# A change to a kernel

A Trainium2 kernel in Tile for eight cores. Each change is traced through the code before it is run; then its result is given, and at the end why.

## The inputs

From the reference program:

~~~python
D_MODEL = 1024
BATCH = 1
SEQ = 256
DEPTH = 2
CHUNK = 64
Q_BLOCK = 128
HEAD_DIM = 64
N_HEADS_DIFF = 4
N_HEADS_SB = 4
N_HEADS_FOX = 4
DIFF_VDIM = 2 * HEAD_DIM
WIDTH_DIFF = N_HEADS_DIFF * DIFF_VDIM
WIDTH_SB = N_HEADS_SB * HEAD_DIM
WIDTH_FOX = N_HEADS_FOX * HEAD_DIM
N_BRANCH = 3
ROPE_THETA = 10000.0
N_EXPERTS = 8
TOP_K = 2
D_FF = 3584
ALPHA = (2 * DEPTH) ** 0.25
BETA = (8 * DEPTH) ** -0.25
N_DENSE = (DEPTH + 1) // 2
N_MOE = DEPTH // 2
SPLIT_SIZES = (
    N_HEADS_DIFF * 2 * HEAD_DIM,
    N_HEADS_DIFF * 2 * HEAD_DIM,
    WIDTH_DIFF,
    WIDTH_SB, WIDTH_SB, WIDTH_SB,
    WIDTH_FOX, WIDTH_FOX, WIDTH_FOX,
    N_HEADS_FOX,
    N_BRANCH * D_MODEL,
)
N_IN = sum(SPLIT_SIZES)
kernel_name = "hybrid_diff_stickbreak_fox_moe_deepnorm"
~~~

The reference program's inputs, by name, type and shape, before any split over the cores:

~~~text
x: bfloat16 [1, 256, 1024]
ln_in_g: bfloat16 [1024]
ln_in_b: bfloat16 [1024]
w_in: bfloat16 [2, 1024, 6148]
b_forget: bfloat16 [2, 4]
lam_q1: bfloat16 [2, 64]
lam_k1: bfloat16 [2, 64]
lam_q2: bfloat16 [2, 64]
lam_k2: bfloat16 [2, 64]
diff_norm_g: bfloat16 [2, 128]
w_up_diff: bfloat16 [2, 512, 1024]
w_up_sb: bfloat16 [2, 256, 1024]
w_up_fox: bfloat16 [2, 256, 1024]
w_out: bfloat16 [2, 1024, 1024]
ln_mix_g: bfloat16 [2, 1024]
ln_mix_b: bfloat16 [2, 1024]
ln_ffn_g: bfloat16 [2, 1024]
ln_ffn_b: bfloat16 [2, 1024]
w_gate_dense: bfloat16 [1, 1024, 3584]
w_up_dense: bfloat16 [1, 1024, 3584]
w_down_dense: bfloat16 [1, 3584, 1024]
w_router: bfloat16 [1, 1024, 8]
b_router: bfloat16 [1, 8]
w_gate_moe: bfloat16 [1, 8, 1024, 3584]
w_up_moe: bfloat16 [1, 8, 1024, 3584]
w_down_moe: bfloat16 [1, 8, 3584, 1024]
~~~

## The kernel

This version passes the check below. Parts that the changes do not touch are left out, as marked.

~~~python
import math
import numpy as np
import concourse.bass as bass
from concourse import mybir
S = 256
D = 1024
DFF = 3584
FFC = DFF // 8
NIN = 6148
ALPHA = 4.0 ** 0.25
AF = mybir.ActivationFunctionType
AL = mybir.AluOpType
AX = mybir.AxisListType
GROUPS = [list(range(8))]
# ... lines 15 to 68 left out
def kernel(tc, ins, outs):
    nc = tc.nc
    bf = mybir.dt.bfloat16
# ... lines 72 to 86 left out
    with ExitStack() as st:
        big = st.enter_context(tc.sbuf_pool(name="big", bufs=1))
        act = st.enter_context(tc.sbuf_pool(name="act", bufs=1))
        pp = st.enter_context(tc.psum_pool(name="pp", bufs=7))
        pw_ = st.enter_context(tc.psum_pool(name="pwarm", bufs=1))
        stm = ExitStack()
        mix = stm.enter_context(tc.sbuf_pool(name="mix", bufs=1))
        con = wrk = mix
        def bank(dt=f32, n=512):
            return pp.tile([128, n], dt, tag="bank", name="bank")
        def ld(out, in_, after=None, eng=None):
            d = (eng or nc.sync).dma_start(out=out, in_=in_)
            if after is not None:
                tc.add_manual_dep(d.ins, after.ins.name, mybir.DependencyInfo(mybir.DependencyClass.Sync, mybir.DependencyReason.DATA), reason="pace")
            return d
        sched = st.enter_context(tc.manual_schedule(engines={mybir.EngineType.SP}))
        nc.scalar.preload_act_table_set("natural_log_exp_and_others")
        xa = con.tile([128, 2, D], bf, tag="oall", name="xa")
        xsrc = ins["x"][0].rearrange("(t p) f -> t p f", p=128)
        ld(out=xa[:, 0, :], in_=xsrc[0])
        ld(out=xa[:, 1, :], in_=xsrc[1], eng=nc.scalar)
        idt = act.tile([128, 128], bf, name="idt")
# ... lines 109 to 117 stand in the diff
        ld(out=prow0[8:16, :], in_=ins["ln_in_b"][:].rearrange("(c f) -> c f", f=128), eng=nc.scalar)
        WQ = 385
        KB = 1024
        OFF_DN = 90 * KB
        def load_qkv(l, after=None):
            w = mix.tile([128, 8, WQ], bf, tag="wqkv", name=f"wqkv{l}")
            wi = ins["w_in"][l]
            for i, (bd, bs) in enumerate(((0, 1536), (64, 2304), (512, 1792), (576, 2560), (1024, 2048), (1088, 2816))):
                off = h64 + hd64 + sf * (bs - bd) + bd
                ld(out=w[:, :, 64 * i : 64 * i + 64], in_=wi[:, bass.ds(off, 64)].rearrange("(k p) f -> p k f", p=128), after=after)
            ld(out=w[:, :, 384:385], in_=wi[:, bass.ds(head + 3072, 1)].rearrange("(k p) f -> p k f", p=128), after=after)
            return w
        def load_gates(l, after=None):
            w = mix.tile([128, 8, 384], bf, tag="wgt", name=f"wgt{l}")
            for b in range(3):
                ld(out=w[:, :, b * 128 : b * 128 + 128],
                   in_=ins["w_in"][l][:, bass.ds(pid * 128 + (3076 + b * 1024), 128)].rearrange("(k p) f -> p k f", p=128), after=after)
            return w
        def load_mix(l, after=None):
            wu = con.tile([128, 8, 128], bf, tag="wu", name=f"wu{l}")
            ld(out=wu[:, 0:4, :], in_=ins["w_up_diff"][l].rearrange("(h p) f -> p h f", p=128), after=after)
            ld(out=wu[0:64, 4:8, :], in_=ins["w_up_sb"][l].rearrange("(h p) f -> p h f", p=64), after=after)
            ld(out=wu[64:128, 4:8, :], in_=ins["w_up_fox"][l].rearrange("(h p) f -> p h f", p=64), after=after)
            wo = con.tile([128, D], bf, tag="wo", name=f"wo{l}")
            ld(out=wo[:], in_=ins["w_out"][l], after=after)
            return wu, wo
        wq = [load_qkv(0), None]
        ld(out=xt[:], in_=ins["x"][0, bass.ds(pid * 32, 32), :])
        cf = con.tile([128, 644], f32, name="cf")
        ld(out=cf[:], in_=d_cf[bass.ds(sf, 1), :, :].rearrange("o p f -> p (o f)"))
        cb = con.tile([128, 384], bf, name="cb")
        ld(out=cb[:], in_=d_cb[bass.ds(sf, 1), :, :].rearrange("o p f -> p (o f)"))
        cg = con.tile([128, 384], f32, name="cg")
        ld(out=cg[:], in_=d_cg[:, :])
        sel, nsel, srms = cf[:, 640:641], cf[:, 641:642], cf[:, 642:643]
# ... lines 153 to 171 stand in the diff
        lsel = con.tile([2, 256], f32, name="lsel")
        ld(out=lsel[:], in_=d_ls[:, :])
        r = 0
        for nm, n in (("ln_mix_g", 2), ("ln_mix_b", 2), ("ln_ffn_g", 2), ("ln_ffn_b", 2)):
# ... lines 176 to 188 stand in the diff
        ones1 = act.tile([1, 128], bf, name="ones1")
        nc.vector.memset(ones1[:], 1.0)
        onesv = con.tile([128, 128], bf, name="onesv")
        nc.vector.memset(onesv[:], 1.0 / 128)
        eps5 = act.tile([128, 1], f32, name="eps5")
        nc.vector.memset(eps5[:], 1e-5)
        eps6 = con.tile([128, 1], f32, name="eps6")
        nc.vector.memset(eps6[:], 1e-6)
        prm0 = act.tile([128, 16], f32, name="prm0")
        pt0 = bank(bf, 1024)
        nc.tensor.transpose(pt0[:, 0:16], prow0[:], ident[0:16, 0:16])
        nc.vector.tensor_copy(prm0[:], pt0[:, 0:16])
        st6 = con.tile([128, 2, 2, 6], f32, name="st6")
        mv = con.tile([128, 2, 2], f32, name="mv")
# ... lines 203 to 209 stand in the diff
            nc.vector.bn_aggr(mv[:, t, :], st6[:, t, :, :])
            nc.scalar.activation(lnx[:, t : t + 1], mv[:, t, 1:2], AF.Ln, bias=eps5[:])
            nc.scalar.activation(rsx[:, t : t + 1], lnx[:, t : t + 1], AF.Exp, scale=-0.5)
            nc.vector.tensor_scalar(out=xn[:, t, :], in0=xa[:, t, :], scalar1=mv[:, t, 0:1], scalar2=rsx[:, t : t + 1], op0=AL.subtract, op1=AL.mult)
        for i in range(2):
            b = bank(bf, 1024)
            for c in range(4):
                for t in range(2):
                    nc.tensor.transpose(b[:, c * 256 + t * 128 : c * 256 + t * 128 + 128], xn[:, t, (4 * i + c) * 128 : (4 * i + c) * 128 + 128], ident)
# ... lines 219 to 308 stand in the diff
            pt = bank(bf, 1024)
            nc.tensor.transpose(pt[:, 0:66], prow[0:66, :], ident[0:66, 0:66])
            nc.vector.tensor_copy(prm[:, 16:82], pt[:, 0:66])
            nc.vector.tensor_copy(prm[:, 0:16], prm0[:])
            lp = con.tile([2, 2, 64], f32, name="lp")
            nc.vector.tensor_tensor(out=lp[:], in0=lamt[:, 0::2, :], in1=lamt[:, 1::2, :], op=AL.mult)
            ls2 = con.tile([2, 2], f32, name="ls2")
            nc.vector.tensor_reduce(ls2[:], lp[:], axis=AX.X, op=AL.add)
# ... lines 317 to 319 left out
            nc.vector.tensor_tensor(out=ldif[:], in0=le2[:, 1:2], in1=le2[:, 0:1], op=AL.subtract)
            plam = bank()
            for l in range(2):
                li = 0.8 - 0.6 * math.exp(-0.3 * l)
                nc.tensor.matmul(plam[:, l : l + 1], lsel[:, l * 128 : l * 128 + 128], ldif[:], start=True, stop=True)
                nc.vector.tensor_scalar(out=nlam[:, l : l + 1], in0=plam[:, l : l + 1], scalar1=-li, scalar2=sel, op0=AL.add, op1=AL.mult)
                nc.vector.tensor_scalar(out=nlam[:, l : l + 1], in0=nlam[:, l : l + 1], scalar1=nsel, scalar2=None, op0=AL.add)
                nc.vector.tensor_scalar(out=gdn[:, l : l + 1], in0=prm[:, 80 + l : 81 + l], scalar1=1.0 - li, scalar2=sel, op0=AL.mult, op1=AL.mult)
                nc.vector.tensor_scalar(out=gdn[:, l : l + 1], in0=gdn[:, l : l + 1], scalar1=nsel, scalar2=None, op0=AL.add)
        res0 = act.tile([128, 8, 32], f32, tag="res", name="res")
        def input_residual():
            parameters()
# ... lines 332 to 340 stand in the diff
                a = None
                for c in range(8):
# ... lines 343 to 355 stand in the diff
            for i, src in enumerate((pq, pk)):
                qc = wrk.tile([128, 256], bf, name=f"qc{i}")
                qs = wrk.tile([128, 256], bf, name=f"qs{i}")
                nc.vector.tensor_tensor(out=qc[:], in0=src[:, 0:256], in1=cf[:, 0:256], op=AL.mult)
                nc.vector.tensor_tensor(out=qs[:], in0=src[:, 0:256], in1=cf[:, 256:512], op=AL.mult)
                rope.append((qc, qs))
            for i, (qc, qs) in enumerate(rope):
                b = bank()
                nc.tensor.matmul(b[:, 0:256], ident, qc[:], start=True, stop=False)
                nc.tensor.matmul(b[:, 0:256], cb[:, 256:384], qs[:], start=False, stop=True)
                if i == 0:
                    nc.scalar.activation(qr[:, 0:256], b[:, 0:256], AF.Copy, scale=0.125)
                else:
                    nc.vector.tensor_copy(qr[:, 256:512], b[:, 0:256])
# ... lines 370 to 376 stand in the diff
            nc.scalar.activation(fa[:], fp, AF.Abs)
            fe = wrk.tile([128, 2], f32, name="fe")
            nc.scalar.activation(fe[:], fa[:], AF.Exp, scale=-1.0)
            fl = wrk.tile([128, 2], f32, name="fl")
            nc.scalar.activation(fl[:], fe[:], AF.Ln, bias=1.0)
            lf = wrk.tile([128, 2], f32, name="lf")
            nc.vector.scalar_tensor_tensor(out=lf[:], in0=fp, scalar=0.0, in1=fl[:], op0=AL.min, op1=AL.subtract)
            lfb = wrk.tile([128, 2, 128], f32, name="lfb")
            nc.gpsimd.tensor_scalar(out=lfb[:], in0=lf[:].unsqueeze(2).to_broadcast([128, 2, 128]), scalar1=nsel, scalar2=None, op0=AL.mult)
            vp = pv[:].rearrange("p (t f) -> p t f", t=2)
            v0 = wrk.tile([128, 2, 128], bf, name="v0")
            nc.scalar.activation(v0[:], vp[:, :, 0:128], AF.Copy, scale=sel)
            v1 = wrk.tile([128, 2, 128], bf, name="v1")
            nc.vector.tensor_tensor(out=v1[:], in0=vp[:, :, 0:128], in1=cf[:, 512:640].unsqueeze(1).to_broadcast([128, 2, 128]), op=AL.mult)
            va = vat[l]
            nc.vector.tensor_scalar(out=va[:, :, 0:64], in0=vp[:, :, 0:64], scalar1=nsel, scalar2=None, op0=AL.mult)
            mm = nc.tensor.matmul
            kw = dict(skip_group_check=True)
            psb = bank()
            mm(psb[:, 0:128], ident, cb[:, 128:256], start=True, stop=False, **kw)
            mm(psb[:, 256:384], ident, cb[:, 128:256], start=False, stop=False, **kw)
            mm(psb[:, 0:256], k[0:64, 0:128], q[0:64, :], start=False, stop=False, **kw)
            mm(psb[:, 256:384], k[0:64, 128:256], q[0:64, 128:256], start=False, stop=False, **kw)
            ss = []
            for m in range(2):
                b = bank()
                r = slice(64 * m, 64 * m + 64)
                mm(b[:, 0:128], ident, cb[:, 0:128], start=True, stop=False, **kw)
# ... lines 405 to 435 left out
            for m in range(2):
# ... lines 437 to 442 left out
                for qi in range(2):
                    nc.vector.tensor_scalar(out=dg[:, m, qi, :], in0=ident, scalar1=rs[:, m, qi : qi + 1], scalar2=None, op0=AL.mult)
            for m in range(2):
                pT = bank()
                for i, qi in enumerate((0, 1, 1)):
                    mm(pT[:, 128 * i : 128 * i + 128], pr[:, m, 128 * i : 128 * i + 128], dg[:, m, qi, :], start=True, stop=True, **kw)
                if m == 0:
                    nc.vector.tensor_copy(wT[:, m, :], pT[:, 0:384])
                else:
                    nc.scalar.copy(wT[:, m, :], pT[:, 0:384])
            terms = [(va, sat), (v0, wT[:, 0, :]), (v1, wT[:, 1, :])]
            first = True
            for vv, ww in terms:
                for kb, wl, ol, n in ((0, 0, 0, 256), (1, 256, 128, 128)):
                    mm(po[:, ol : ol + n], vv[:, kb, :], ww[:, wl : wl + n], start=first, stop=vv is v1, **kw)
                    first = False
            osq = wrk.tile([128, 256], bf, name="osq")
            nc.scalar.activation(osq[:], po[:, 0:256], AF.Square)
            pms = bank()
            mm(pms[:, 0:256], onesv[:], osq[:], start=True, stop=True)
            lms = wrk.tile([128, 256], f32, name="lms")
            nc.scalar.activation(lms[:], pms[:, 0:256], AF.Ln, bias=eps6[:])
            rms = wrk.tile([128, 256], f32, name="rms")
            ex = nc.scalar.activation(rms[:], lms[:], AF.Exp, scale=srms)
            osend = mix.tile([128, 256], bf, tag="osend", name="osend")
            a = nc.vector.scalar_tensor_tensor(out=osend[:], in0=po[:, 0:256], scalar=gdn[:, l : l + 1], in1=rms[:], op0=AL.mult, op1=AL.mult)
            if h_up:
                h_up(a)
            gate(2)
# ... lines 472 to 478 stand in the diff
            th = wrk.tile([128, 3, 256], f32, tag="th", bufs=1, name="th")
            g0 = nc.scalar.activation(th[:, 0:2, :].rearrange("p b t -> p (b t)"), pg[0][:], AF.Tanh, scale=0.5)
            nc.scalar.activation(th[:, 2, :], pg[1][:, 0:256], AF.Tanh, scale=0.5)
            ctx.__exit__(None, None, None)
            pu = [bank(), bank()]
            mg = wrk.tile([128, 256], bf, name="mg")
            mt = wrk.tile([128, 2, 3, 128], f32, tag="mt", bufs=1, name="mt")
            ma = wrk.tile([128, 2, 128], f32, name="ma")
            bks = [bank() for _ in range(4)]
            for t in range(2):
                r = slice(t * 128, t * 128 + 128)
                for h in range(4):
                    mm(pu[0][:, t * 256 : t * 256 + 128], wu[:, h, :], oall[:, h, r], start=h == 0, stop=h == 3, **kw)
                for h in range(4):
                    mm(pu[0][:, t * 256 + 128 : t * 256 + 256], wu[0:64, 4 + h, :], oall[0:64, 4 + h, r], start=h == 0, stop=h == 3, **kw)
                for h in range(4):
                    mm(pu[1][:, t * 128 : t * 128 + 128], wu[64:128, 4 + h, :], oall[64:128, 4 + h, r], start=h == 0, stop=h == 3, **kw)
            for t in range(2):
                r = slice(t * 128, t * 128 + 128)
                nc.vector.scalar_tensor_tensor(out=mt[:, t, 0:2, :], in0=th[:, 0:2, r], scalar=1.0, in1=pu[0][:, t * 256 : t * 256 + 256].rearrange("p (b t) -> p b t", b=2), op0=AL.add, op1=AL.mult)
                nc.vector.scalar_tensor_tensor(out=mt[:, t, 2, :], in0=th[:, 2, r], scalar=1.0, in1=pu[1][:, t * 128 : t * 128 + 128], op0=AL.add, op1=AL.mult)
                nc.vector.tensor_tensor(out=ma[:, t, :], in0=mt[:, t, 0, :], in1=mt[:, t, 1, :], op=AL.add)
                nc.vector.tensor_tensor(out=mg[:, r], in0=ma[:, t, :], in1=mt[:, t, 2, :], op=AL.add)
            for t in range(2):
# ... lines 503 to 512 stand in the diff
            for _ in range(min(n, len(moe_q))):
                nm, j, i = moe_q.pop(0)
                if (nm, j) not in wme:
                    wme[nm, j] = big.tile([128, 8, 512], bf, offset=8 * KB * len(wme), name=f"{nm}{j}")
                ld(out=wme[nm, j][:, :, i * 256 : i * 256 + 256], in_=ins[nm][0, 0, :, j * 512 + i * 256 : j * 512 + i * 256 + 256].rearrange("(k p) f -> p k f", p=128), after=a)
        def window(n, *first):
            def hook(a):
                for f in first:
                    f(a)
                moe_load(n, a)
            return hook
        def load_qkv1(a):
            wq[1] = load_qkv(1, a)
        def load_mix1(a):
            wg[1] = load_gates(1, a)
            wmix[1] = load_mix(1, a)
# ... lines 529 to 587 stand in the diff
        nc.tensor.matmul(ppos[:, 1:2], tb[:, 128:256], selb[:, 0:1], start=False, stop=True, skip_group_check=True)
        pos = moe.tile([128, 2], f32, name="pos")
        nc.vector.tensor_copy(pos[:], ppos[:, 0:2])
        so = moe.tile([128, 2, 256], bf, name="so")
        for t in range(2):
            nc.vector.tensor_scalar(out=so[:, t, :], in0=tb[:, 256:512], scalar1=pos[:, t : t + 1], scalar2=sel[:, t : t + 1], op0=AL.is_equal, op1=AL.mult)
        ws = moe.tile([128, 2], f32, name="ws")
        nc.vector.tensor_tensor(out=ws[:], in0=mx8[:, :, 0], in1=mx8[:, :, 1], op=AL.add)
        wd = moe.tile([128, 2], f32, name="wd")
        nc.vector.scalar_tensor_tensor(out=wd[:], in0=ws[:], scalar=-0.5, in1=le[:], op0=AL.mult, op1=AL.add)
        wt = moe.tile([128, 2], f32, name="wt")
        nc.scalar.activation(wt[:], wd[:], AF.Tanh)
        wv = moe.tile([128, 2], f32, name="wv")
        nc.vector.tensor_scalar(out=wv[:], in0=wt[:], scalar1=0.5, scalar2=0.5, op0=AL.mult, op1=AL.add)
        whl = moe.tile([128, 2, 2], bf, name="whl")
        nc.vector.tensor_copy(whl[:, :, 0], wv[:])
        nc.vector.tensor_tensor(out=whl[:, :, 1], in0=wv[:], in1=whl[:, :, 0], op=AL.subtract)
        def expert(s0):
            hg = moe.tile([128, 8, 128], bf, name=f"hg{s0}", tag="hgy")
            for i in range(2):
                b = bank()
                for j in range(4):
                    c = 4 * i + j
                    for t in range(2):
                        nc.tensor.matmul(b[:, j * 128 : j * 128 + 128], ht[:, t, c * 128 : c * 128 + 128], so[:, t, s0 : s0 + 128], start=t == 0, stop=t == 1)
                if i == 0:
                    nc.vector.tensor_copy(hg[:, 0:4, :].rearrange("p c s -> p (c s)"), b[:])
                else:
                    nc.scalar.copy(hg[:, 4:8, :].rearrange("p c s -> p (c s)"), b[:])
            pws = bank()
            for t in range(2):
                nc.tensor.matmul(pws[:, 0:2], so[:, t, s0 : s0 + 128], whl[:, t, :], start=t == 0, stop=t == 1)
            wsl = moe.tile([128, 1], f32, name=f"wsl{s0}", tag="wsl")
            nc.vector.tensor_reduce(wsl[:], pws[:, 0:2], axis=AX.X, op=AL.add)
            pst = bank(bf, 1024)
            for t in range(2):
                nc.tensor.transpose(pst[:, t * 128 : t * 128 + 128], so[:, t, s0 : s0 + 128], ident)
            sT = moe.tile([128, 256], bf, name=f"sT{s0}", tag="sT")
            nc.vector.tensor_copy(sT[:], pst[:, 0:256])
            aM = moe.tile([128, 28, 128], bf, name=f"aM{s0}", tag="aM")
            for j in range(7):
                bg, bu = bank(), bank()
                for nm, b in (("w_gate_moe", bg), ("w_up_moe", bu)):
# ... lines 631 to 666 stand in the diff
~~~

## The check

Each version is built for the chip and then run in the instruction-level simulator with its race detector on. The run must end, and the outputs must be finite and agree with the reference within bounds. A version can fail by a data race, a semaphore race, a deadlock, NaN or inf, wrong values, a read of memory that it has not written, or a refusal by the build. The simulator fills memory that was never written with NaN and refuses most reads of bytes that still belong to an earlier tile. Tile gives a tile its slot at its first write; tiles of one tag take their slots in the order in which the code first writes them, while other ready work may be reordered; a deadlock over slots is found when the kernel is built.

## Change 1, to the kernel above

~~~diff
--- before.py
+++ after.py
@@ -109,9 +109,16 @@
         ld(out=idt[:], in_=d_id[:, :])
         ident = idt[:]
         xt = con.tile([32, D], bf, tag="sg", name="xt")
+        wtile = act.tile([128, 512], bf, name="wtile")
+        nc.vector.memset(wtile[:], 0.5)
+        wbank = pw_.tile([128, 512], f32, name="wbank")
         onest = act.tile([128, 128], bf, name="onest")
         nc.vector.memset(onest[:], 1.0 / 1024)
         onesm = onest[:]
+        def warm(n, cols=512):
+            for _ in range(n):
+                tc.keep_in_program_order(nc.tensor.matmul(wbank[:, 0:cols], onesm, wtile[:, 0:cols], start=True, stop=True))
+        warm(13)
         prow = con.tile([82, 128], bf, name="prow")
         prow0 = con.tile([16, 128], bf, name="prow0")
         ld(out=prow0[0:8, :], in_=ins["ln_in_g"][:].rearrange("(c f) -> c f", f=128), eng=nc.scalar)
@@ -153,19 +160,8 @@
         vat = [con.tile([128, 2, 128], bf, name=f"vat{l}") for l in range(2)]
         for l in range(2):
             nc.gpsimd.memset(vat[l][:], 0.0)
-        wtile = act.tile([128, 512], bf, name="wtile")
-        nc.vector.memset(wtile[:], 0.5)
-        wbank = pw_.tile([128, 512], f32, name="wbank")
-        def warm(n, cols=512):
-            for _ in range(n):
-                tc.keep_in_program_order(nc.tensor.matmul(wbank[:, 0:cols], onesm, wtile[:, 0:cols], start=True, stop=True))
         bfg = con.tile([1, 2], bf, name="bfg")
         ld(out=bfg[:], in_=ins["b_forget"][:, bass.ds(head, 1)].rearrange("l o -> o l"))
-        wg = [load_gates(0), None]
-        wmix = [load_mix(0), None]
-        wdg = big.tile([128, 8, FFC], bf, offset=OFF_DN, name="wdg")
-        wdu = big.tile([128, 8, FFC], bf, offset=OFF_DN + 7 * KB, name="wdu")
-        wdd = big.tile([112, 4, D], bf, offset=OFF_DN + 14 * KB, name="wdd")
         lamt = con.tile([2, 4, 64], bf, name="lamt")
         for i, nm in enumerate(("lam_q1", "lam_k1", "lam_q2", "lam_k2")):
             ld(out=lamt[:, i, :], in_=ins[nm][:, :])
@@ -176,13 +172,18 @@
             ld(out=prow[r : r + 8 * n, :], in_=ins[nm][:, :].rearrange("l (c f) -> (l c) f", f=128))
             r += 8 * n
         ld(out=prow[64:66, :], in_=ins["diff_norm_g"][:, :])
+        wg = [load_gates(0), None]
+        wmix = [load_mix(0), None]
+        wdgu = big.tile([128, 8, 2 * FFC], bf, offset=OFF_DN, name="wdgu")
+        wdd = big.tile([128, 4, D], bf, offset=OFF_DN + 14 * KB, name="wdd")
         tb = act.tile([128, 512], bf, name="tb")
         ld(out=tb[:], in_=d_tb[:, :])
         esel = act.tile([128, 8], f32, name="esel")
         ld(out=esel[:], in_=d_es[bass.ds(pid, 1), :, :].rearrange("o p f -> p (o f)"))
         wr = act.tile([128, 8, 8], bf, name="wr")
-        ld(out=wdg[:], in_=ins["w_gate_dense"][0].rearrange("(k p) f -> p k f", p=128))
-        ld(out=wdu[:], in_=ins["w_up_dense"][0].rearrange("(k p) f -> p k f", p=128))
+        ld(out=wdgu[:, :, 0:448], in_=ins["w_gate_dense"][0].rearrange("(k p) f -> p k f", p=128))
+        ld(out=wdgu[:, :, 512:896], in_=ins["w_up_dense"][0][:, 0:384].rearrange("(k p) f -> p k f", p=128))
+        ld(out=wdgu[:, :, 448:512], in_=ins["w_up_dense"][0][:, 384:448].rearrange("(k p) f -> p k f", p=128))
         ld(out=wr[:], in_=ins["w_router"][0].rearrange("(k p) f -> p k f", p=128))
         brt = act.tile([1, 8], bf, name="brt")
         ld(out=brt[:], in_=ins["b_router"][:, :])
@@ -203,7 +204,11 @@
         lnx = con.tile([128, 2], f32, name="lnx")
         rsx = con.tile([128, 2], f32, name="rsx")
         xn = con.tile([128, 2, D], bf, tag="th", name="xn")
-        hT = act.tile([128, 8, S], bf, tag="hT", name="hT")
+        def new_hT():
+            return [act.tile([128, 4, S], bf, tag=f"hT{i}", name=f"hT{i}") for i in range(2)]
+        def feat(tiles):
+            return lambda c: tiles[c // 4][:, c % 4, :]
+        hT = feat(new_hT())
         for t in range(2):
             for j in range(2):
                 nc.vector.bn_stats(st6[:, t, j, :], xa[:, t, j * 512 : j * 512 + 512])
@@ -219,90 +224,88 @@
             for j in range(4):
                 c = 4 * i + j
                 if j % 2 == 0:
-                    nc.vector.tensor_scalar(out=hT[:, c, :], in0=b[:, j * 256 : j * 256 + 256], scalar1=prm0[:, c : c + 1], scalar2=prm0[:, 8 + c : 9 + c], op0=AL.mult, op1=AL.add)
+                    nc.vector.tensor_scalar(out=hT(c), in0=b[:, j * 256 : j * 256 + 256], scalar1=prm0[:, c : c + 1], scalar2=prm0[:, 8 + c : 9 + c], op0=AL.mult, op1=AL.add)
                 else:
-                    nc.scalar.activation(hT[:, c, :], b[:, j * 256 : j * 256 + 256], AF.Identity, scale=prm0[:, c : c + 1], bias=prm0[:, 8 + c : 9 + c])
+                    nc.scalar.activation(hT(c), b[:, j * 256 : j * 256 + 256], AF.Identity, scale=prm0[:, c : c + 1], bias=prm0[:, 8 + c : 9 + c])
         prm = act.tile([128, 82], f32, name="prm")
         def col8(i):
             return prm[:, i * 8 : i * 8 + 8].unsqueeze(2).to_broadcast([128, 8, 32])
-        WA, WB, WC = 10, 3, 12
-        def exchange(out_t, in_ap, **kw):
-            with tc.collective(replica_groups=GROUPS, shared_outs=[out_t[:]], sems=1) as cc:
-                (recv,) = cc.sems
-                inc = cc.remote_dma_broadcast_einops(out_t[:], in_ap, remote_sem=recv, **kw)
-                cc.wait_inc(recv, inc, acquire=[out_t[:]])
+        WA, WB, WC = 10, 2, 10
+        def exchange(pairs, **kw):
+            with tc.collective(replica_groups=GROUPS, shared_outs=[o[:] for o, _ in pairs], sems=len(pairs)) as cc:
+                incs = [cc.remote_dma_broadcast_einops(o[:], src, remote_sem=sem, **kw) for (o, src), sem in zip(pairs, cc.sems)]
+                for (o, _), sem, inc in zip(pairs, cc.sems, incs):
+                    cc.wait_inc(sem, inc, acquire=[o[:]])
         def pl_act(name):
             tc.keep_in_program_order(nc.scalar.preload_act_table_set(name))
-        def layernorm(zz, gi, bi, out_ap, res):
-            z = zz[:]
+        def layernorm(zp, gi, bi, outs_, filler=None):
             zb = act.tile([128, 2, 8, 32], bf, name="zb")
-            nc.scalar.activation(zb[:, 1, :, :], z, AF.Square)
-            nc.vector.tensor_copy(zb[:, 0, :, :], z)
+            for i in range(2):
+                nc.scalar.activation(zb[:, 1, 4 * i : 4 * i + 4, :].rearrange("p c t -> p (c t)"), zp[i], AF.Square)
+                nc.vector.tensor_copy(zb[:, 0, 4 * i : 4 * i + 4, :].rearrange("p c t -> p (c t)"), zp[i])
             ps = bank()
             for c in range(8):
                 nc.tensor.matmul(ps[:, 0:64].rearrange("p (a t) -> p a t", a=2), onesm, zb[:, :, c, :], start=c == 0, stop=c == 7)
+            if filler:
+                filler()
             m2 = act.tile([128, 32], f32, name="m2")
             nc.scalar.activation(m2[:], ps[:, 0:32], AF.Square)
+            mean = act.tile([128, 32], f32, name="mean")
+            nc.vector.tensor_copy(mean[:], ps[:, 0:32])
+            t1 = act.tile([128, 8, 32], f32, name="t1")
+            for i in range(2):
+                nc.vector.tensor_tensor(out=t1[:, 4 * i : 4 * i + 4, :], in0=zp[i].rearrange("p (c t) -> p c t", c=4), in1=mean[:].unsqueeze(1).to_broadcast([128, 4, 32]), op=AL.subtract)
             var = act.tile([128, 32], f32, name="var")
             nc.vector.tensor_tensor(out=var[:], in0=ps[:, 32:64], in1=m2[:], op=AL.subtract)
             lnv = act.tile([128, 32], f32, name="lnv")
             nc.scalar.activation(lnv[:], var[:], AF.Ln, bias=eps5[:])
             rstd = act.tile([128, 32], f32, name="rstd")
             nc.scalar.activation(rstd[:], lnv[:], AF.Exp, scale=-0.5)
-            t1 = act.tile([128, 8, 32], f32, name="t1")
-            nc.vector.tensor_tensor(out=t1[:], in0=z, in1=ps[:, 0:32].unsqueeze(1).to_broadcast([128, 8, 32]), op=AL.subtract)
             t2 = act.tile([128, 8, 32], f32, name="t2")
             nc.vector.tensor_tensor(out=t2[:], in0=t1[:], in1=col8(gi), op=AL.mult)
             t3 = act.tile([128, 8, 32], f32, tag="t1", name="t3")
-            nc.vector.tensor_tensor(out=t3[:], in0=t2[:], in1=rstd[:].unsqueeze(1).to_broadcast([128, 8, 32]), op=AL.mult)
-            a = nc.vector.tensor_tensor(out=out_ap, in0=t3[:], in1=col8(bi), op=AL.add)
-            if res is not None:
-                nc.gpsimd.tensor_tensor(out=res[:], in0=t3[:], in1=col8(bi), op=AL.add)
-            return a
-        def gather_h(zz, gi, bi, hook=None):
-            hs = act.tile([128, 8, 32], bf, tag="hs", name="hs")
+            for i in range(2):
+                cs = slice(4 * i, 4 * i + 4)
+                nc.vector.tensor_tensor(out=t3[:, cs, :], in0=t2[:, cs, :], in1=rstd[:].unsqueeze(1).to_broadcast([128, 4, 32]), op=AL.mult)
+                a = nc.vector.tensor_tensor(out=outs_[i], in0=t3[:, cs, :], in1=col8(bi)[:, cs, :], op=AL.add)
+            return a, t3
+        def gather_h(zp, gi, bi, hook=None):
+            hs = [act.tile([128, 4, 32], bf, tag=f"hs{i}", name=f"hs{i}") for i in range(2)]
             res = act.tile([128, 8, 32], f32, tag="res", name="res")
-            a = layernorm(zz, gi, bi, hs[:], res)
+            a, t3 = layernorm(zp, gi, bi, [h[:] for h in hs], lambda: warm(WC))
             if hook:
                 hook(a)
-            warm(WC)
-            hT = act.tile([128, 8, S], bf, tag="hT", name="hT")
-            exchange(hT, hs[:], repeat="R p c t -> S p c (R t)")
-            return hT, res
-        def reduce_partials(banks, res, hook=None, scale=1.0, halves=False):
-            send = act.tile([128, 8, 8, 32], bf, tag="send", name="send")
-            if halves:
-                n = 0
-                for t in range(2):
-                    for i, b in enumerate(banks):
-                        o = send[:, 4 * t : 4 * t + 4, 2 * i : 2 * i + 2, :].rearrange("p s c t -> p c s t")
-                        src = b[:, t * 256 : t * 256 + 256].rearrange("p (c s t) -> p c s t", c=2, s=4)
-                        if i % 2 == 0:
-                            a = nc.vector.tensor_scalar(out=o, in0=src, scalar1=scale, scalar2=None, op0=AL.mult)
-                        else:
-                            a = nc.scalar.activation(o, src, AF.Copy, scale=scale)
-            else:
-                for i, b in enumerate(banks):
-                    o = send[:, :, 2 * i : 2 * i + 2, :].rearrange("p s c t -> p c s t")
-                    src = b[:].rearrange("p (c s t) -> p c s t", c=2, s=8)
-                    if i % 2 == 0:
-                        nc.vector.tensor_copy(o, src)
-                    else:
-                        a = nc.scalar.copy(o, src)
+            tiles = new_hT()
+            exchange([(tiles[i], hs[i][:]) for i in range(2)], repeat="R p c t -> S p c (R t)")
+            nc.vector.tensor_tensor(out=res[:], in0=t3[:], in1=col8(bi), op=AL.add)
+            return feat(tiles), res
+        def residual_psum(res):
+            zp = [bank(), bank()]
+            for i in range(2):
+                nc.tensor.matmul(zp[i][:, 0:128], aident[:], res[:, 4 * i : 4 * i + 4, :].rearrange("p c t -> p (c t)"), start=True, stop=False, skip_group_check=True)
+            return [b[:, 0:128] for b in zp]
+        def new_send():
+            return [act.tile([128, 8, 4, 32], bf, tag=f"send{i}", name=f"send{i}") for i in range(2)]
+        def send_copy(send, i, b, scale=1.0):
+            o = send[i // 2][:, :, 2 * (i % 2) : 2 * (i % 2) + 2, :].rearrange("p s c t -> p c s t")
+            src = b[:].rearrange("p (c s t) -> p c s t", c=2, s=8)
+            if i % 2 == 0:
+                return nc.vector.tensor_scalar(out=o, in0=src, scalar1=scale, scalar2=None, op0=AL.mult)
+            return nc.scalar.activation(o, src, AF.Copy, scale=scale)
+        def reduce_partials(send, a, res, hook=None):
+            recv = [act.tile([128, 8, 4, 32], bf, tag=f"recv{i}", name=f"recv{i}") for i in range(2)]
             if hook:
                 hook(a)
-            recv = act.tile([128, 8, 8, 32], bf, tag="recv", name="recv")
             pl_act("natural_log_exp_and_others")
+            zp = residual_psum(res)
             warm(WA)
-            exchange(recv, send[:], rearrange="R p S c t -> S p R c t")
-            ps = bank()
-            for r in range(8):
-                nc.tensor.matmul(ps[:, 0:256], ident, recv[:, r, :, :].rearrange("p c t -> p (c t)"), start=r == 0, stop=r == 7)
+            exchange([(recv[i], send[i][:]) for i in range(2)], rearrange="R p S c t -> S p R c t")
+            for i in range(2):
+                for r in range(8):
+                    nc.tensor.matmul(zp[i], ident, recv[i][:, r, :, :].rearrange("p c t -> p (c t)"), start=False, stop=r == 7, skip_group_check=True)
             warm(WB)
-            zz = act.tile([128, 8, 32], f32, tag="zz", name="zz")
-            nc.vector.scalar_tensor_tensor(out=zz[:].rearrange("p c t -> p (c t)"), in0=res[:].rearrange("p c t -> p (c t)"),
-                                           scalar=ALPHA, in1=ps[:, 0:256], op0=AL.mult, op1=AL.add)
-            return zz
+            return zp
+        aident = act.tile([128, 128], f32, name="aident")
         nlam = con.tile([128, 2], f32, name="nlam")
         gdn = con.tile([128, 2], f32, name="gdn")
         def parameters():
@@ -332,9 +335,8 @@
             px = bank(bf, 1024)
             for c in range(8):
                 nc.tensor.transpose(px[:, c * 32 : c * 32 + 32], xt[:, c * 128 : c * 128 + 128], ident[0:32, 0:32])
-            zz = act.tile([128, 8, 32], f32, tag="zz", name="zz")
-            nc.vector.tensor_copy(zz[:].rearrange("p c t -> p (c t)"), px[:, 0:256])
-            layernorm(zz, 0, 1, res0[:], None)
+            nc.vector.tensor_scalar(out=aident[:], in0=ident, scalar1=ALPHA, scalar2=None, op0=AL.mult)
+            layernorm([px[:, 0:128], px[:, 128:256]], 0, 1, [res0[:, 0:4, :], res0[:, 4:8, :]])
         def mixer(l, hT, res, h_up=None, h_red=None, h_mid=None):
             w = wq[l]
             def proj(ps, lo, hi, lhs, rhs, start_bank):
@@ -343,13 +345,15 @@
                     m = nc.tensor.matmul(ps[:, lo:hi], lhs(c), rhs(c), start=(c == 0 and start_bank), stop=c == 7, skip_group_check=True)
                     a = a or m
                 return a
-            hc = lambda c: hT[:, c, :]
+            hc = lambda c: hT(c)
             pq, pk = bank(), bank()
-            proj(pq, 0, 256, lambda c: w[:, c, 0:128], hc, True)
-            proj(pk, 0, 256, lambda c: w[:, c, 128:256], hc, True)
+            for hf in range(2):
+                for b, lo in ((pq, 0), (pk, 128)):
+                    for c in range(4 * hf, 4 * hf + 4):
+                        nc.tensor.matmul(b[:, 0:256], w[:, c, lo : lo + 128], hT(c), start=c == 0, stop=c == 7)
             pv = bank()
             for t in range(2):
-                proj(pv, t * 256, t * 256 + 129, lambda c: hT[:, c, t * 128 : t * 128 + 128], lambda c: w[:, c, 256:385], t == 0)
+                proj(pv, t * 256, t * 256 + 129, lambda c: hT(c)[:, t * 128 : t * 128 + 128], lambda c: w[:, c, 256:385], t == 0)
                 nc.tensor.matmul(pv[:, t * 256 + 128 : t * 256 + 129], ones1[:], bfg[:, l : l + 1], start=False, stop=True, skip_group_check=True)
             qr = wrk.tile([128, 512], bf, name="qr")
             rope = []
@@ -370,7 +374,7 @@
             pg = [bank(), bank()]
             def gate(b):
                 for c in range(8):
-                    nc.tensor.matmul(pg[b // 2][:, (b % 2) * 256 : (b % 2) * 256 + 256], wg[l][:, c, b * 128 : b * 128 + 128], hT[:, c, :], start=c == 0, stop=c == 7)
+                    nc.tensor.matmul(pg[b // 2][:, (b % 2) * 256 : (b % 2) * 256 + 256], wg[l][:, c, b * 128 : b * 128 + 128], hT(c), start=c == 0, stop=c == 7)
             q, k = qr[:, 0:256], qr[:, 256:512]
             fp = pv[:].rearrange("p (t f) -> p t f", t=2)[:, :, 128]
             fa = wrk.tile([128, 2], f32, name="fa")
@@ -472,7 +476,7 @@
             warm(3)
             wu, wo = wmix[l]
             oall = mix.tile([128, 8, 256], bf, tag="oall", name="oall")
-            exchange(oall, osend[:], repeat="R p q -> S p R q")
+            exchange([(oall, osend[:])], repeat="R p q -> S p R q")
             ctx = tc.issue_after(ex.ins)
             ctx.__enter__()
             pl_act("silu_and_others")
@@ -503,10 +507,14 @@
                 for i in range(4):
                     for j in range(2):
                         f = (2 * i + j) * 128
-                        mm(bks[i][:, t * 256 + j * 128 : t * 256 + j * 128 + 128], wo[:, f : f + 128], mg[:, t * 128 : t * 128 + 128], start=True, stop=True, **kw)
-            return reduce_partials(bks, res, h_red, 0.5, True)
+                        mm(bks[i][:, j * 256 + t * 128 : j * 256 + t * 128 + 128], wo[:, f : f + 128], mg[:, t * 128 : t * 128 + 128], start=True, stop=True, **kw)
+            send = new_send()
+            for i in range(4):
+                a = send_copy(send, i, bks[i], 0.5)
+            return reduce_partials(send, a, res, h_red)
         def dn_d(a):
-            ld(out=wdd[:], in_=ins["w_down_dense"][0].rearrange("(k p) f -> p k f", p=112), after=a)
+            ld(out=wdd[:, 0:3, :], in_=ins["w_down_dense"][0][0:384, :].rearrange("(k p) f -> p k f", p=128), after=a)
+            ld(out=wdd[64:128, 3, :], in_=ins["w_down_dense"][0][384:448, :], after=a)
         wme = {}
         moe_q = [(nm, j, i) for j in range(7) for nm in ("w_gate_moe", "w_up_moe") for i in range(2)]
         def moe_load(n, a):
@@ -529,59 +537,59 @@
         zz = mixer(0, hT, res0, window(1, dn_d), window(3), input_residual)
         hT, res = gather_h(zz, 2, 4, window(5, load_qkv1))
         pl_act("silu_and_others")
-        pgs = [bank() for _ in range(2)]
-        pus = [bank() for _ in range(2)]
-        aT = mix.tile([112, 4, 256], bf, tag="aT", name="aT")
-        for i in range(2):
-            for w, dst in ((wdg, pgs[i]), (wdu, pus[i])):
-                for j in range(2):
-                    f = (2 * i + j) * 112
-                    for c in range(8):
-                        nc.tensor.matmul(dst[0:112, j * 256 : j * 256 + 256], w[:, c, f : f + 112], hT[:, c, :], start=c == 0, stop=c == 7)
-            sg = wrk.tile([112, 512], f32, tag="sg", name="sg")
-            nc.scalar.activation(sg[:], pgs[i][0:112, :], AF.Silu)
-            nc.vector.tensor_tensor(out=aT[:, 2 * i : 2 * i + 2, :].rearrange("p j t -> p (j t)"), in0=sg[:], in1=pus[i][0:112, :], op=AL.mult)
-        bks = []
+        aT = mix.tile([128, 4, 256], bf, tag="aT", name="aT")
+        for m in (0, 1, 2, 3):
+            b = bank()
+            for j, f in enumerate((128 * m, 512 + 128 * m) if m < 3 else (384,)):
+                for c in range(8):
+                    nc.tensor.matmul(b[:, j * 256 : j * 256 + 256], wdgu[:, c, f : f + 128], hT(c), start=c == 0, stop=c == 7)
+            sg = wrk.tile([128, 256], f32, tag="sg", name="sg")
+            if m < 3:
+                nc.scalar.activation(sg[:], b[:, 0:256], AF.Silu)
+                nc.vector.tensor_tensor(out=aT[:, m, :], in0=sg[:], in1=b[:, 256:512], op=AL.mult)
+            else:
+                nc.scalar.activation(sg[64:128, :], b[0:64, 0:256], AF.Silu)
+                nc.vector.tensor_tensor(out=aT[64:128, 3, :], in0=sg[64:128, :], in1=b[64:128, 0:256], op=AL.mult)
+        send = new_send()
         for i in range(4):
             b = bank()
             for j in range(2):
                 f = (2 * i + j) * 128
                 for k in range(4):
-                    nc.tensor.matmul(b[:, j * 256 : j * 256 + 256], wdd[:, k, f : f + 128], aT[:, k, :], start=k == 0, stop=k == 3)
-            bks.append(b)
-        zz = reduce_partials(bks, res, window(3))
+                    r = slice(64 if k == 3 else 0, 128)
+                    nc.tensor.matmul(b[:, j * 256 : j * 256 + 256], wdd[r, k, f : f + 128], aT[r, k, :], start=k == 0, stop=k == 3)
+            a = send_copy(send, i, b)
+        zz = reduce_partials(send, a, res, window(3))
         hT, res = gather_h(zz, 6, 8, window(4, load_mix1))
         zz = mixer(1, hT, res, window(3), window(3))
         stm.close()
         moe = st.enter_context(tc.sbuf_pool(name="moe", bufs=1, reuse_waits="tile"))
         hT, res = gather_h(zz, 3, 5, window(99))
         pl_act("silu_and_others")
-        wdn = []
+        wdn = {}
         pl = bank()
         for t in range(2):
             for c in range(8):
-                nc.tensor.matmul(pl[:, t * 8 : t * 8 + 8], hT[:, c, t * 128 : t * 128 + 128], wr[:, c, :], start=c == 0, stop=False, skip_group_check=True)
+                nc.tensor.matmul(pl[:, t * 8 : t * 8 + 8], hT(c)[:, t * 128 : t * 128 + 128], wr[:, c, :], start=c == 0, stop=False, skip_group_check=True)
             nc.tensor.matmul(pl[:, t * 8 : t * 8 + 8], ones1[:], brt[:], start=False, stop=True, skip_group_check=True)
         ht = moe.tile([128, 2, D], bf, name="ht")
         for t in range(2):
             b = bank(bf, 1024)
             for c in range(8):
-                nc.tensor.transpose(b[:, c * 128 : c * 128 + 128], hT[:, c, t * 128 : t * 128 + 128], ident)
+                nc.tensor.transpose(b[:, c * 128 : c * 128 + 128], hT(c)[:, t * 128 : t * 128 + 128], ident)
             for i in range(2):
                 nc.scalar.copy(ht[:, t, i * 512 : i * 512 + 512], b[:, i * 512 : i * 512 + 512])
-        lg = moe.tile([128, 2, 8], f32, name="lg")
-        nc.vector.tensor_copy(lg[:].rearrange("p t e -> p (t e)"), pl[:, 0:16])
         mx8 = moe.tile([128, 2, 8], f32, name="mx8")
         for t in range(2):
-            nc.vector.max(mx8[:, t, :], lg[:, t, :])
+            nc.vector.max(mx8[:, t, :], pl[:, t * 8 : t * 8 + 8])
         lsl = moe.tile([128, 2, 8], f32, name="lsl")
-        nc.vector.tensor_tensor(out=lsl[:], in0=lg[:], in1=esel[:].unsqueeze(1).to_broadcast([128, 2, 8]), op=AL.mult)
+        nc.vector.tensor_tensor(out=lsl[:], in0=pl[:, 0:16].rearrange("p (t e) -> p t e", t=2), in1=esel[:].unsqueeze(1).to_broadcast([128, 2, 8]), op=AL.mult)
         le = moe.tile([128, 2], f32, name="le")
         nc.vector.tensor_reduce(le[:], lsl[:], axis=AX.X, op=AL.add)
+        selb = moe.tile([128, 2], bf, name="selb")
+        nc.vector.tensor_tensor(out=selb[:], in0=le[:], in1=mx8[:, :, 1], op=AL.is_ge)
         sel = moe.tile([128, 2], f32, name="sel")
         nc.vector.tensor_tensor(out=sel[:], in0=le[:], in1=mx8[:, :, 1], op=AL.is_ge)
-        selb = moe.tile([128, 2], bf, name="selb")
-        nc.vector.tensor_copy(selb[:], sel[:])
         ppos = bank()
         nc.tensor.matmul(ppos[:, 0:1], tb[:, 0:128], selb[:, 0:1], start=True, stop=True, skip_group_check=True)
         nc.tensor.matmul(ppos[:, 1:2], tb[:, 0:128], selb[:, 1:2], start=True, stop=False, skip_group_check=True)
@@ -631,36 +639,51 @@
                     for i in range(4):
                         for c in range(8):
                             nc.tensor.matmul(b[:, i * 128 : i * 128 + 128], wme[nm, j][:, c, i * 128 : i * 128 + 128], hg[:, c, :], start=c == 0, stop=c == 7)
-                sg = moe.tile([128, 512], bf, name="sg", bufs=2)
+                sg = moe.tile([128, 512], bf, tag="sg", name="sg", bufs=2)
                 nc.scalar.activation(sg[:], bg[:], AF.Silu)
                 nc.vector.tensor_tensor(out=aM[:, 4 * j : 4 * j + 4, :].rearrange("p j t -> p (j t)"), in0=sg[:], in1=bu[:], op=AL.mult)
             yg = moe.tile([128, D], bf, name=f"yg{s0}", tag="hgy")
             py = [bank(), bank()]
-            for k in range(28):
-                for i in range(2):
-                    nc.tensor.matmul(py[i][:], aM[:, k, :], wdn[k // 4][:, k % 4, i * 512 : i * 512 + 512], start=k == 0, stop=k == 27)
-            nc.vector.tensor_scalar(out=yg[:, 0:512], in0=py[0][:], scalar1=wsl[:], scalar2=None, op0=AL.mult)
-            nc.scalar.activation(yg[:, 512:1024], py[1][:], AF.Copy, scale=wsl[:])
-            bks = [bank() for _ in range(4)]
-            for i in range(4):
-                for j in range(2):
-                    f = (2 * i + j) * 128
-                    nc.tensor.matmul(bks[i][:, j * 256 : j * 256 + 256], yg[:, f : f + 128], sT[:], start=True, stop=True)
-            return bks
-        for k in range(0, 28, 4):
-            t = moe.tile([128, 4, D], bf, name=f"wdn{k}")
-            ld(out=t[:], in_=ins["w_down_moe"][0, 0, k * 128 : k * 128 + 512, :].rearrange("(k p) f -> p k f", p=128))
-            wdn.append(t)
-        bks = expert(0)
-        zz = reduce_partials(bks, res)
-        ho = moe.tile([128, 8, 32], bf, name="ho")
-        layernorm(zz, 7, 9, ho[:], None)
-        fin = moe.tile([32, D], bf, tag="hgy", name="fin")
-        b = bank(bf, 1024)
-        for c in range(8):
-            nc.tensor.transpose(b[0:32, c * 128 : c * 128 + 128], ho[:, c, :], ident)
-        nc.vector.tensor_copy(fin[:, 0:512], b[0:32, 0:512])
-        nc.scalar.copy(fin[:, 512:1024], b[0:32, 512:1024])
-        fall = big.tile([32, 8, D], bf, offset=0, name="fall")
-        exchange(fall, fin[:], repeat="R p f -> S p R f")
-        nc.sync.dma_start(out=outs[0][0].rearrange("(r p) f -> p r f", p=32), in_=fall[:])
+            send = new_send()
+            def scatter(i):
+                if i == 0:
+                    nc.vector.tensor_scalar(out=yg[:, 0:512], in0=py[0][:], scalar1=wsl[:], scalar2=None, op0=AL.mult)
+                else:
+                    nc.vector.tensor_scalar(out=yg[:, 512:768], in0=py[1][:, 0:256], scalar1=wsl[:], scalar2=None, op0=AL.mult)
+                    nc.scalar.activation(yg[:, 768:1024], py[1][:, 256:512], AF.Copy, scale=wsl[:])
+                for b_ in range(2 * i, 2 * i + 2):
+                    b = bank()
+                    for j in range(2):
+                        f = (2 * b_ + j) * 128
+                        nc.tensor.matmul(b[:, j * 256 : j * 256 + 256], yg[:, f : f + 128], sT[:], start=True, stop=True)
+                    a = send_copy(send, b_, b)
+                return a
+            for i in range(2):
+                for k in range(28):
+                    nc.tensor.matmul(py[i][:], aM[:, k, :], wdn[i, k // 4][:, k % 4, :], start=k == 0, stop=k == 27)
+                    if i == 1 and k == 9:
+                        scatter(0)
+            return send, scatter(1)
+        for i in range(2):
+            for k in range(7):
+                t = moe.tile([128, 4, 512], bf, name=f"wdn{i}_{k}")
+                ld(out=t[:], in_=ins["w_down_moe"][0, 0, k * 512 : k * 512 + 512, i * 512 : i * 512 + 512].rearrange("(k p) f -> p k f", p=128))
+                wdn[i, k] = t
+        send, a = expert(0)
+        zz = reduce_partials(send, a, res)
+        ho = [moe.tile([128, 4, 32], bf, name=f"ho{i}") for i in range(2)]
+        layernorm(zz, 7, 9, [h[:] for h in ho])
+        fin = [moe.tile([32, 512], bf, tag="sg", bufs=2, name=f"fin{i}") for i in range(2)]
+        for i in range(2):
+            b = bank(bf, 1024)
+            for c in range(4):
+                nc.tensor.transpose(b[0:32, c * 128 : c * 128 + 128], ho[i][:, c, :], ident)
+            if i == 0:
+                nc.vector.tensor_copy(fin[i][:], b[0:32, 0:512])
+            else:
+                nc.scalar.copy(fin[i][:], b[0:32, 0:512])
+        fall = [big.tile([32, 8, 512], bf, offset=8 * KB * i, name=f"fall{i}") for i in range(2)]
+        exchange([(fall[i], fin[i][:]) for i in range(2)], repeat="R p f -> S p R f")
+        dst = outs[0][0].rearrange("(r p) f -> p r f", p=32)
+        nc.sync.dma_start(out=dst[:, :, 0:512], in_=fall[0][:])
+        nc.scalar.dma_start(out=dst[:, :, 512:1024], in_=fall[1][:])
~~~

### Trace

1. The diff in order.
 - Warm-up tiles `wtile`, `wbank` and `warm` move up, with `warm(13)`; they use one `pwarm` bank.
 - `load_gates(0)` and `load_mix(0)` move below the `prow` loads. `wdg`/`wdu` merge into `wdgu`, `wdd` becomes 128 rows, and there are three new loads.
 - `hT` becomes two tiles (tags `hT0`, `hT1`) behind `feat`.
 - `exchange` takes pairs, with one semaphore for each pair.
 - `layernorm` reads PSUM halves. `gather_h` splits `hs` and computes `res` later.
 - `residual_psum`, `send_copy` and `aident` are new; `send` and `recv` are split.
 - `input_residual`, the q/k projections and the gate now index `hT(c)`.
 - The mixer tail changes column order in `bks`, and `dn_d` loads in two parts.
 - The dense FFN is repacked; the router drops `lg`.
 - The expert splits `wdn`, `yg`, `fin` and `fall`.

2. Early warm-up. `nc.vector.memset(wtile[:], 0.5)` and the `onest` memset both precede `warm(13)` in the code, so both matmul operands have a writer under those names. `wbank` is only ever written by PE, with start and stop set. The old definitions are removed, so no name is defined twice. Closed.

3. Dense weights. `wdgu` is 8·896·2 = 14336 bytes, that is 14 KiB at `OFF_DN`; `wdd` at `OFF_DN + 14 * KB` takes 8 KiB. They do not overlap. The columns written are 0:448, 512:896 and 448:512, so all 896 are covered. For m=0 the reads are 0:128 and 512:640; for m=2 they are 256:384 and 768:896; for m=3 they are 384:512, which holds gate 384..447 followed by up 384..447.

4. Does m=3 pair the right halves? Output partitions 0–63 are gate, 64–127 are up. `nc.scalar.activation(sg[64:128, :], b[0:64, 0:256], AF.Silu)` moves from quadrant 0 to quadrant 2 with 64 lanes. The product then reads `sg[64:128, :]` and `b[64:128, 0:256]`, one SBUF and one PSUM input, both starting at partition 64. `aT[64:128, 3, :]` holds features 384..447.

5. Are the unwritten rows 0–63 of `aT[:, 3]` or `wdd[:, 3]` read? `r = slice(64 if k == 3 else 0, 128)` limits both operands to 64:128, and `ld(out=wdd[64:128, 3, :]` writes weight rows 384..447 there. For k=0..2, row 128k+p meets feature 128m+p. The K=64 matmul uses the lower row half while its neighbours use all rows. The Trainium skill's page on PSUM warns of different row tiles writing one bank. Here the k=0..2 matmuls occupy every row group, including 64–127, so the 64-row one cannot run beside them as a disjoint tile. The next j also begins with a full-row matmul. Closed.

6. Split `hT` and exchange. `new_hT` gives two [128,4,256] tiles; `tiles[c // 4][:, c % 4, :]` sends c=0 to tile 0 slot 0, c=5 to tile 1 slot 1 and c=7 to tile 1 slot 3. `hs[i]` is [128,4,32], and `"R p c t -> S p c (R t)"` fills 256 tokens. Can one wait be met by the other half's arrivals? `zip(pairs, cc.sems)` gives each pair its own semaphore, and each `cc.wait_inc(sem, inc, acquire=[o[:]])` acquires only its tile. All outputs stand in `shared_outs`. With eight ranks and one pair (`oall`) the form reduces to the old one.

7. Layernorm. `zp[i]` is 128 columns of f32, or of bf16 for `px`. Square and copy fill `zb` chunks 0:4 then 4:8 before the eight statistics matmuls read them. `t1` takes `zp[i]` from PSUM and `mean` from SBUF; `var` takes `ps` and `m2`. No operation has two PSUM tensors, so the second-input-reads-zero rule on the PSUM page is not touched. `t3` has the tag of `t1`: `t2` has consumed `t1` first, and `t3` reads `t2`. The late `res` write reads `t3`; the next `t1` is in a later layernorm and waits for that read under Tile's release.

8. Is old `res` overwritten too early? Tag `res` has one slot. `residual_psum(res)` reads it in `reduce_partials`, and the new `res` is written in the following `gather_h`. The matmul precedes it in the code, so the slot release orders them. `aident` is written in `input_residual`, which `mixer(0, ...)` receives as `h_mid`. That call stands in a left-out line; `gdn`, also made by `input_residual`, is read for `osend` before `reduce_partials`. Both `aident` and `res` are f32.

9. Accumulation. `zp[i]` opens with start=True from `aident`, then eight recv matmuls use start=False, stop at r=7. Anything else with start=True in those banks between them? `warm(WA)` writes `wbank`, and each `bank()` is its own bank. Result: ALPHA·res plus eight partials, as the removed `scalar_tensor_tensor` gave. In q/k, `pq` and `pk` interleave halves but are separate banks, so neither start clears the other.

10. Bank slots, seven. Mixer tail: `pu` 2 and `bks` 4 make 6; `zp[0]` takes the seventh and `zp[1]` a bank freed by the `mt` operations. These precede it and depend on nothing later. Layernorm adds `ps` to two `zp`. Expert: `py` 2, a scatter bank each in turn, then `zp`. In `input_residual`, `px` now stays live until `t1`, so `px` and `ps` overlap. How many mixer banks are live at `h_mid` is not printed, so no cycle can be shown there.

11. Send layout. In the mixer, `j * 256 + t * 128` puts chunk j first and tokens second, matching `"p (c s t) -> p c s t"` with c=2, s=8. Bank i=3 goes to `send[1]`, chunks 2:4, global chunks 6 and 7. Recv [128,8,4,32] flattens to 128 columns per r, the width of `zp[i]`. Each start=True there clears bits, not finished data.

12. Router. `max` reads eight f32 from `pl`; `lsl` reads `pl` and SBUF `esel`. `le` equals the chosen logit exactly, so `is_ge` is unchanged; `selb` gets 0 or 1 in bf16 before `ppos` reads it.

13. Expert. `wdn[i, k // 4][:, k % 4, :]`: k=0 is tile 0 slot 0, k=9 is tile 2 slot 1, k=27 is tile 6 slot 3, rows 128k. `scatter(0)` runs at i=1, k=9, after `py[0]` stopped at k=27. It covers b_=0,1, features 0..511 of `yg`; `scatter(1)` writes 512:768 and 768:1024 before b_=2,3. `yg` reuses `hgy` after the last `hg` matmul. `fin0`, `fin1` take the two `sg` slots, 1 KiB each. `fall` tiles occupy 0–8 and 8–16 KiB, the old range, and the two output stores cover columns 0:512 and 512:1024.

14. Forecast. No step reached a fault. The riskiest new access is the partition-64 half of the dense FFN, closed by `r = slice(64 if k == 3 else 0, 128)` with its load and Silu lines. The remaining doubt is the bank count around `h_mid` in left-out lines. The version is expected to pass.

Verdict before the run: it passes the check (chance of passing: 83 in 100).

### Result

The version passed the check.

## Why change 1 passed

A near version was refused by the build:

~~~text
ValueError: Not enough space for pool "moe" with 75.4375 kb per partition, max_allocated=0 in MemoryType.SB. There was 74.84375 kb per partition left
Pool allocated at kernel.py:637
~~~

From that version to this one:

~~~diff
--- before.py
+++ after.py
@@ -283,5 +283,5 @@
             zp = [bank(), bank()]
             for i in range(2):
-                nc.tensor.matmul(zp[i][:, 0:128], aident[:], res[:, 4 * i : 4 * i + 4, :].rearrange("p c t -> p (c t)"), start=True, stop=False)
+                nc.tensor.matmul(zp[i][:, 0:128], aident[:], res[:, 4 * i : 4 * i + 4, :].rearrange("p c t -> p (c t)"), start=True, stop=False, skip_group_check=True)
             return [b[:, 0:128] for b in zp]
         def new_send():
@@ -640,5 +640,5 @@
                         for c in range(8):
                             nc.tensor.matmul(b[:, i * 128 : i * 128 + 128], wme[nm, j][:, c, i * 128 : i * 128 + 128], hg[:, c, :], start=c == 0, stop=c == 7)
-                sg = moe.tile([128, 512], bf, name="sg", bufs=2)
+                sg = moe.tile([128, 512], bf, tag="sg", name="sg", bufs=2)
                 nc.scalar.activation(sg[:], bg[:], AF.Silu)
                 nc.vector.tensor_tensor(out=aM[:, 4 * j : 4 * j + 4, :].rearrange("p j t -> p (j t)"), in0=sg[:], in1=bu[:], op=AL.mult)
@@ -674,5 +674,5 @@
         ho = [moe.tile([128, 4, 32], bf, name=f"ho{i}") for i in range(2)]
         layernorm(zz, 7, 9, [h[:] for h in ho])
-        fin = [moe.tile([32, 512], bf, name=f"fin{i}") for i in range(2)]
+        fin = [moe.tile([32, 512], bf, tag="sg", bufs=2, name=f"fin{i}") for i in range(2)]
         for i in range(2):
             b = bank(bf, 1024)
~~~

What broke in the near version was the room for pool `moe`. The message for the near version decides it: the pool asked for 75.4375 KiB per partition and 74.84375 were left, an overrun of 0.59375 KiB.

The printed shapes reproduce that request. `wdn` is 14 tiles of 4 KiB, `aM` 7, `ht` 4, `hgy` 2, the two `sg` slots 2, `so` 1, `sT` 0.5, `ho` 0.5: 73 KiB. The twelve small tiles, each rounded up to a multiple of 32 bytes, take 448 bytes, giving 73.4375. Two separate `fin` tiles of 1 KiB give 75.4375.

In the version that passed, `fin = [moe.tile([32, 512], bf, tag="sg", bufs=2, name=f"fin{i}") for i in range(2)]` reuses the slots of `sg`, so the request is 73.4375 and 1.40625 KiB remain if the space left is unchanged. The reuse is safe by the code: each `sg` has its last read in the multiply into `aM`, long before `fin` is written.

The rule that a pool must fit comes from the message; slot sharing by tag is Tile's. The `skip_group_check=True` hunk is not what this message names; its effect alone was not run.

On a chip. No chip run of this version is shown, and a pass in the simulator leaves that open.

The trace in hindsight. The forecast was right. Step 1 is false in one item: `input_residual` does not index `hT(c)`; its changed lines write `aident` and pass the two halves of `px` to `layernorm`, as steps 8 and 10 use it. The verdict does not rest on that item.

Step 13 met the deciding line, "`fin0`, `fin1` take the two `sg` slots, 1 KiB each", but for slot order only. No step added up pool `moe`, so the fit, 73.4375 KiB against 74.84375, stayed unexamined although it was the nearest risk. Step 9 also passed over why `skip_group_check=True` stands on the `aident` matmul.

Step 8 rested on a left-out call of `h_mid`, and step 10 left the bank count there open. The pass settles both for the build and the simulator: no slot cycle, and no unwritten read of `aident`.

To carry over. When a change splits tiles in a pool that nearly fills its space, add the pool up by tag with its padding, and check which new tiles share a tag whose earlier tiles are already fully read.
